# A change to a kernel

A Trainium2 kernel in raw Bass. Each change is traced through the code before it is run; then its result is given, and at the end why.

## The inputs

From the reference program:

~~~python
D_MODEL = 1024
BATCH = 1
SEQ = 2048
DEPTH = 1
CHUNK = 64
Q_BLOCK = 128
A_HEADS = 4
A_DH = D_MODEL // 16
B_HEADS = 8
B_DH = D_MODEL // 16
IDX_HEADS = 16
IDX_DH = 64
TOPK_MAX = 256
D_FF = 4 * D_MODEL
EPS = 1e-6
D_MIX = A_HEADS * 2 * A_DH + B_HEADS * B_DH
IN_SIZES = (A_HEADS * 2 * A_DH, A_HEADS * 2 * A_DH, A_HEADS * 2 * A_DH,
            B_HEADS * B_DH, B_DH, B_DH,
            IDX_HEADS * IDX_DH, IDX_DH, IDX_HEADS)
N_IN = sum(IN_SIZES)
kernel_name = "hybrid_diffattn_dsa_adaln_block"
_drawn_inputs = setup_inputs
def setup_inputs(seed: int = 0) -> dict:
    key = jax.random.key(seed)
    ks = jax.random.split(key, 16)
    nrm = jax.random.normal
    f32 = jnp.float32
    return {
        "x": nrm(ks[0], (BATCH, SEQ, D_MODEL), f32),
        "c": nrm(ks[1], (BATCH, D_MODEL), f32),
        "norm1_g": 1.0 + 0.02 * nrm(ks[2], (DEPTH, D_MODEL), f32),
        "norm2_g": 1.0 + 0.02 * nrm(ks[3], (DEPTH, D_MODEL), f32),
        "w_ada": nrm(ks[4], (DEPTH, D_MODEL, 6 * D_MODEL), f32) * D_MODEL ** -0.5,
        "b_ada": 0.02 * nrm(ks[5], (DEPTH, 6 * D_MODEL), f32),
        "w_in": nrm(ks[6], (DEPTH, D_MODEL, N_IN), f32) * D_MODEL ** -0.5,
        "lam_q1": 0.1 * nrm(ks[7], (DEPTH, A_DH), f32),
        "lam_k1": 0.1 * nrm(ks[8], (DEPTH, A_DH), f32),
        "lam_q2": 0.1 * nrm(ks[9], (DEPTH, A_DH), f32),
        "lam_k2": 0.1 * nrm(ks[10], (DEPTH, A_DH), f32),
        "subln_g": 1.0 + 0.02 * nrm(ks[11], (DEPTH, 2 * A_DH), f32),
        "w_out": nrm(ks[12], (DEPTH, D_MIX, D_MODEL), f32) * D_MIX ** -0.5,
        "w_ff1": nrm(ks[13], (DEPTH, D_MODEL, D_FF), f32) * D_MODEL ** -0.5,
        "w_ff2": nrm(ks[14], (DEPTH, D_FF, D_MODEL), f32) * D_FF ** -0.5,
        "final_g": 1.0 + 0.02 * nrm(ks[15], (D_MODEL,), f32),
    }
def setup_inputs(seed=0):
    import zlib
    import numpy as np
    out = dict(_drawn_inputs(seed))
    spreads = {}
    factors = {'norm2_g': 10.555,
     'lam_q1': 37.576,
     'lam_k1': 59.432,
     'lam_q2': 33.307,
     'lam_k2': 53.107,
     'subln_g': 7.725,
     'final_g': 7.947}
    for name, (base, spread) in spreads.items():
        noise = np.random.default_rng([zlib.crc32(name.encode()), seed]).standard_normal(out[name].shape)
        drawn = base * np.exp(spread * noise) if base else spread * noise
        out[name] = __import__('jax').numpy.asarray(drawn.astype(out[name].dtype))
    for name, factor in factors.items():
        out[name] = (out[name] * factor).astype(out[name].dtype)
    return out
~~~

## The kernel

This version passes the check below. Parts that the changes do not touch are left out, as marked.

~~~python
import math
from contextlib import ExitStack
import concourse.bass as bass
from concourse import mybir
F32 = mybir.dt.float32
F32R = mybir.dt.float32r
I32 = mybir.dt.int32
U8 = mybir.dt.uint8
I8 = mybir.dt.int8
ALU = mybir.AluOpType
ACT = mybir.ActivationFunctionType
AX = mybir.AxisListType
P = 128
SEQ = 2048
DM = 1024
KT = DM // P
FF = 4 * DM
NB = SEQ // P
GT = 512
NG = SEQ // GT
DH = 64
A_HEADS, B_HEADS, I_HEADS = 4, 8, 16
N_IN = 3280
CT = (N_IN + P - 1) // P
LAST_COLS = N_IN - (CT - 1) * P
R_AQ, R_AK, R_AV, R_BQ, R_BK, R_BV, R_IQ, R_IK, R_IW = 0, 512, 1024, 1536, 2048, 2112, 2176, 3200, 3264
# ... lines 27 to 33 left out
TOPK_ROUNDS = 24
SHIFT_EXP = -12.0 * math.log(2.0)
SCH = 1024
QU = 3
# ... lines 38 to 41 left out
INDEX_TILES = list(range(R_IQ // P, CT))
SPLIT = 12
def bc(ap, n=P):
    return ap.partition_broadcast(n)
class Scratch:
    def __init__(self, nc):
        def t(name, shape):
            return nc.dram_tensor("dram_" + name, shape, F32, kind="Internal").ap()
        self.proj_hi = t("proj_hi", [CT * P, SEQ])
# ... lines 51 to 57 stand in the diff
        self.h2 = t("h2", [SEQ, DM])
        self.aop = t("aop", [7, FF // 2, SEQ // 2])
# ... lines 60 to 62 left out
        def sb(name, shape, dt=F32):
            return ctx.enter_context(nc.sbuf_tensor(name, shape, dt))
        self.ident = sb("ident", [P, P])
        self.cols = sb("cols", [P, 4, KT])
        self.neg_lam = sb("neg_lam", [P, 1])
def index_projection(nc, keep, scr, x, w_in, ht_hi, ht_lo, xt_first, ada_first, lamt, w_early, c, norm1_g, norm2_g, w_ada, b_ada,
# ... lines 69 to 78 left out
    TG = GT // P
    EV = 2
    WS = 3
    PB = 3
# ... lines 83 to 88 left out
    with ExitStack() as ctx:
        def sb(name, shape, dt=F32):
            return ctx.enter_context(nc.sbuf_tensor(name, shape, dt))
        def sem(name):
            return ctx.enter_context(nc.semaphore(name))
# ... lines 94 to 111 left out
        w_hi = sb("w_hi", [P, WS, KT, P], F32R)
        w_lo = sb("w_lo", [P, WS, KT, P], F32R)
        ev_hi = sb("ev_hi", [P, EV, GT], F32R)
        ev_lo = sb("ev_lo", [P, EV, GT], F32R)
        scale = sb("scale", [P, 1])
        tps = ctx.enter_context(nc.psum_tensor("tps", [P, 4, GT], F32))
        ps = ctx.enter_context(nc.psum_tensor("ps", [P, PB, GT], F32))
# ... lines 119 to 133 left out
        s_wlo = sem("s_w_lo")
        s_mm = sem("s_products")
        s_ehi = sem("s_evac_hi")
        s_elo = sem("s_evac_lo")
        s_st = [sem(f"s_stored{n}") for n in range(EV)]
# ... lines 139 to 144 left out
        s_id = sem("s_ident")
# ... lines 146 to 150 left out
        s_vt = sem("s_vectors_turned")
# ... lines 152 to 172 left out
        with nc.Block(no_gpsimd_drain=True) as block:
# ... lines 174 to 211 left out
            def _(sp):
                sp.dma_start(ccol[:], c.rearrange("o (p k) -> p (o k)", k=KT)).then_inc(s_c, 16)
                for at, e in enumerate(FIRST_CHUNKS):
                    if at == 2:
                        sp.dma_start(xt(0)[:], x_view[0]).then_inc(s_x[0], 16)
                    for h in range(2):
                        sp.dma_start(ada_in(at, h), ada_view[:, h * KH:(h + 1) * KH, e * GT:(e + 1) * GT]
                                     ).then_inc(s_ada[at][h], 16)
                for i in (1, 2):
                    tile = INDEX_TILES[i]
                    sp.dma_start(raw(i), w_view[:, :, tile * P:(tile + 1) * P]).then_inc(s_we[i - 1], 16)
                sp.dma_start(xt(1)[:], x_view[1]).then_inc(s_x[1], 16)
                for n, (i, g) in enumerate(order):
                    if n % EARLY == 0 and n // EARLY + 2 < NG:
                        sp.wait_ge(s_tp, KT * (n // EARLY + 1))
                        sp.dma_start(xt(n // EARLY)[:], x_view[n // EARLY + 2]).then_inc(s_x[n // EARLY % 2], 16)
                    sp.wait_ge(s_elo, n + 1)
                    row = INDEX_TILES[i] * P
                    for part, dst in ((ev_hi, scr.proj_hi), (ev_lo, scr.proj_lo)):
                        sp.dma_start(dst[row:row + P, g * GT:(g + 1) * GT],
                                     part[:, n % EV, :].bitcast(F32)).then_inc(s_st[n % EV], 16)
                sp.wait_ge(s_gr, 1)
                sp.dma_start(scr.gates.rearrange("n (k p) -> (n k) p", p=P), grow[:]).then_inc(s_gate, 16)
                for slot in range(EV):
                    sp.wait_ge(s_st[slot], 32 * (len(order) // EV))
                sp.wait_ge(s_gate, 16)
# ... lines 238 to 454 left out
            def _(pe):
# ... lines 456 to 493 left out
                for n, (i, g) in enumerate(order):
# ... lines 495 to 500 left out
                    if i < EARLY:
                        if g == 0:
                            pe.wait_ge(s_wlo, i + 1)
                        unit(n, i, g)
                        part = i - 1 if g == 0 else i
                        if g + 1 < NG and part in (0, 1):
                            turn(g + 1, part)
# ... lines 508 to 515 stand in the diff
        self.kind, self.engine, self.cost, self.key = kind, engine, cost, key
        self.after, self.end, self.of = list(after), None, None
        self.block, self.k, self.head, self.c = (fields.get(x) for x in ("block", "k", "head", "c"))
# ... lines 519 to 524 stand in the diff
        streams[stream].append(job)
        return job
    freed, n = [], 0
    for k, b in enumerate(range(2, NB)):
# ... lines 529 to 548 left out
        for r in range(TOPK_ROUNDS):
# ... lines 550 to 553 left out
            last = put(chain, Step("judge", "DVE", 0.4, where, [last], block=b, k=k, r=r, on_act=on_act,
                                   last=(r + 1) % 8 == 7))
# ... lines 556 to 574 stand in the diff
                mm.of = put("evac_lo", Step("evac_lo", "DVE", 0.75, 50 + where, [evac], tile=tile, g=g, n=m))
                mm.of.n_lo = n_lo
# ... lines 577 to 580 left out
    plan, at = [], {name: 0 for name in streams}
# ... lines 582 to 585 left out
        after = list(job.after)
# ... lines 587 to 612 left out
        _, name, job, begin = best
        at[name] += 1
        job.end = clock[job.engine] = begin + job.cost
# ... lines 616 to 620 left out
    for job in plan:
        if job.kind in ("start", "judge"):
            marks[job.k % 2] += 1
        if job.kind in ("start", "judge", "count", "mask"):
            job.marks = marks[job.k % 2]
    return plan, streams
def indexing(nc, keep, scr, w_in, ht_hi, ht_lo):
    w_view = w_in[0].rearrange("(k p) e -> p k e", p=P)
    plan, streams = indexing_plan()
    units = []
    for job in streams["index"]:
        if job.unit == len(units):
# ... lines 633 to 639 stand in the diff
        def sem(name):
            return ctx.enter_context(nc.semaphore(name))
# ... lines 642 to 645 left out
        ident_r = sb("ident_r", [I_HEADS, I_HEADS], F32R)
# ... lines 647 to 651 left out
        w_hi = sb("r_w_hi", [P, 2, KT, P], F32R)
        w_lo = sb("r_w_lo", [P, 2, KT, P], F32R)
        ev_hi = sb("r_ev_hi", [P, 2, GT], F32R)
        ev_lo = sb("r_ev_lo", [P, 2, GT], F32R)
        scale = sb("r_scale", [P, len(REST_TILES)])
        steps = sb("steps", [P, 2, TOPK_ROUNDS])
        tk = sb("tk", [P, 2, 8])
        sps = ctx.enter_context(nc.psum_tensor("isps", [P, 2, SCH], F32))
        ps = ctx.enter_context(nc.psum_tensor("r_ps", [P, 4, GT], F32))
        s_k = sem("s_ki_in")
        s_iwt = sem("s_iw_in")
        s_id = sem("s_ident_r")
# ... lines 664 to 672 left out
        s_mst = [sem(f"s_mask_stored{n}") for n in range(2)]
        s_kept = [sem(f"s_rank_kept{n}") for n in range(3)]
# ... lines 675 to 677 left out
        s_wlo = sem("s_rest_w_lo")
        s_mm = sem("s_rest_products")
        s_ehi = sem("s_rest_evac_hi")
        s_elo = sem("s_rest_evac_lo")
        s_st = [sem(f"s_rest_stored{n}") for n in range(2)]
        s_sc = sem("s_rest_scales")
        TK_NT, TK_N, TK_G, TK_R, TK_LO, TK_HI, TK_NEED, TK_T = range(8)
        with nc.Block(no_gpsimd_drain=True) as block:
            @block.sync
            def _(sp):
                def load_unit(n):
                    b, head, _ = units[n]
                    if n >= IQU:
                        sp.wait_ge(s_qk, units[n - IQU][2])
                    row = R_IQ + head * DH
                    for dst, src in ((q_hi, scr.proj_hi), (q_lo, scr.proj_lo)):
                        view = src[row:row + 2 * DH, b * P:(b + 1) * P].rearrange("(m p) q -> p m q", p=DH)
                        for r in range(2):
                            sp.dma_start(dst[r * DH:(r + 1) * DH, n % IQU].bitcast(F32), view).then_inc(s_q[n % IQU], 16)
                load_unit(0)
                for r, src in enumerate((scr.proj_hi, scr.proj_lo)):
                    sp.dma_start(ki[r * DH:(r + 1) * DH].bitcast(F32), src[R_IK:R_IK + DH, :]).then_inc(s_k, 16)
                for dst, src in ((w_hi, scr.proj_hi), (w_lo, scr.proj_lo)):
                    sp.dma_start(dst[0:I_HEADS].rearrange("h s k c -> h (s k c)").bitcast(F32),
                                 src[R_IW:R_IW + I_HEADS, :]).then_inc(s_iwt, 16)
                for n in range(1, len(units)):
                    load_unit(n)
            @block.gpsimd
            def _(pool):
                def load_w(i):
                    tile = REST_TILES[i]
                    if i:
                        pool.wait_ge(s_wlo, i)
                    pool.dma_start(w_raw[:], w_view[:, :, tile * P:(tile + 1) * P]).then_inc(s_w, 16)
                load_w(0)
# ... lines 713 to 723 stand in the diff
                        for part, dst in ((ev_hi, scr.proj_hi), (ev_lo, scr.proj_lo)):
                            pool.dma_start(dst[job.tile * P:(job.tile + 1) * P, job.g * GT:(job.g + 1) * GT],
                                           part[:, job.n % 2, :].bitcast(F32)).then_inc(s_st[job.n % 2], 16)
# ... lines 727 to 732 left out
                    elif job.kind == "keep":
                        pool.wait_ge(s_acc, job.n)
                        length = P * (job.block + 1)
                        pool.dma_start(scr.ranks[job.block - SPLIT, :, 0:length],
                                       ranks[job.k % 3][:, 0:length]).then_inc(s_kept[job.k % 3], 16)
# ... lines 738 to 748 stand in the diff
                pe.wait_ge(s_iwt, 32)
                for n in range(2, NB):
# ... lines 751 to 756 left out
                for job in plan:
                    if job.kind == "score":
# ... lines 759 to 765 left out
                        for a in range(0, job.width, GT):
                            b = min(a + GT, job.width)
                            for part, q in enumerate((q_hi, q_lo)):
                                mm = nc.tensor.matmul(sps[:, job.n % 2, a:b], q[:, job.unit % IQU, job.head % 2, :],
                                                      ki[:, job.c * SCH + a:job.c * SCH + b],
                                                      start=part == 0, stop=part == 1)
# ... lines 772 to 792 stand in the diff
            def _(act):
                nc.scalar.activation(ident_r[:], keep.ident[0:I_HEADS, 0:I_HEADS], ACT.Copy).then_inc(s_id, 1)
                for job in plan:
                    if job.kind == "relu":
                        act.wait_ge(s_qk, job.n + 1)
                        if job.n >= 2:
                            act.wait_ge(s_acc, job.n - 1)
                        nc.scalar.activation(spare[:, job.n % 2, 0:job.width], sps[:, job.n % 2, 0:job.width],
                                             ACT.Relu).then_inc(s_relu, 1)
                    elif job.kind == "count" and job.on_act:
                        length, q = P * (job.block + 1), job.k % 2
                        act.wait_ge(s_thr[q], job.marks)
                        if job.r == 0 and job.k >= 2:
                            act.wait_ge(s_mst[q], 16 * (job.k // 2))
                        nc.scalar.activation(below[:, q, 0:length].bitcast(I8), ranks[job.k % 3][:, 0:length], ACT.Sign,
                                             bias=tk[:, q, TK_NT:TK_NT + 1],
                                             accum_out=tk[:, q, TK_N:TK_N + 1]).then_inc(s_cnt[q], 1)
                    elif job.kind == "split":
                        act.wait_ge(s_w, 16 * (job.n + 1))
# ... lines 812 to 830 stand in the diff
                step = [0]
# ... lines 832 to 848 left out
                for job in plan:
# ... lines 850 to 919 left out
                    elif job.kind == "lo":
                        dve.wait_ge(s_whi, job.n + 1)
                        nc.vector.tensor_tensor(w_lo[:, job.n % 2], w_raw[:], w_hi[:, job.n % 2].bitcast(F32),
                                                ALU.subtract).then_inc(s_wlo, 1)
# ... lines 924 to 989 stand in the diff
RING = 4
def output_mlp(nc, keep, scr, late, block, done, x, subln_g, w_out, w_ff1, w_ff2, final_g, out):
# ... lines 992 to 994 left out
    HF = FF // 2
# ... lines 996 to 999 left out
    PAIRS = HF // (2 * P)
# ... lines 1001 to 1004 left out
    with ExitStack() as ctx:
        def sb(name, shape, dt=F32):
            return ctx.enter_context(nc.sbuf_tensor(name, shape, dt))
        def sem(name):
            return late.enter_context(nc.semaphore(name))
        with ExitStack() as one:
            def sb1(name, shape, dt=F32):
                return one.enter_context(nc.sbuf_tensor(name, shape, dt))
# ... lines 1013 to 1066 left out
        s_in = [sem(f"s_mix_in{n}") for n in range(2)]
# ... lines 1068 to 1128 left out
        def steps(eng, step, weights=None, early=None):
# ... lines 1130 to 1768 left out
            def add(ii, t):
                dve.wait_ge(c_bk, NT * ii + t + 1)
                def from_bank(dst, src, done=False):
                    ins = nc.vector.tensor_tensor(total[:, dst, t, :], ps[:, t], total[:, src, t, :], ALU.add)
                    if done:
                        ins.then_inc(c_ev, 1)
                if ii == 1:
                    dve.wait_ge(c_x, t + 1)
                    from_bank(B_Z, B_X, True)
                elif ii == 2:
                    from_bank(B_Y, B_X)
                    dve.wait_ge(c_ev, t + 1)
                    from_bank(B_Z, B_Z, True)
                elif ii == 3:
                    from_bank(B_X, B_X, True)
                elif ii == 4:
                    dve.wait_ge(c_ev, NT + t + 1)
                    from_bank(B_W, B_Z)
                    from_bank(B_Y, B_Y, True)
                elif ii == 5:
                    dve.wait_ge(c_pa, t + 1)
                    from_bank(B_Z, B_Z, True)
                elif ii == 6:
                    dve.wait_ge(c_pa, NT + t + 1)
                    from_bank(B_Y, B_Y, True)
# ... lines 1794 to 1949 left out
    def __init__(self, kind, engine, cost, key, group=None, after=(), score=None, **fields):
        self.kind, self.engine, self.cost, self.key, self.group = kind, engine, cost, key, group
        self.after, self.score, self.end = list(after), score, None
        self.n = self.relu = self.turn = self.read = self.marks = self.n_unit = None
        self.what, self.block, self.head = fields.get("what"), fields.get("block"), fields.get("head")
# ... lines 1955 to 1957 left out
        self.r, self.first, self.tiles = fields.get("r"), fields.get("first"), fields.get("tiles")
        self.of, self.pv, self.on_act = fields.get("of"), fields.get("pv"), fields.get("on_act")
        self.slot, self.reader = fields.get("slot"), None
class Group:
    def __init__(self, block, g, n):
        self.block, self.g, self.n, self.sparse, self.heads, self.tiles = block, g, n, g >= 2, [], block + 1
# ... lines 1964 to 1971 left out
    units, groups, masks, reads = 0, [], {}, {}
    last_read = last_combine = None
    def add(stream, job):
        streams[stream].append(job)
        return job
# ... lines 1977 to 1980 left out
    kept, last = {}, None
    for i in range(SPLIT, NB):
        length, size, where = P * (i + 1), P * (i + 1) / SCH, 6 * i - 18.0
# ... lines 1984 to 1994 left out
        kept[i] = add("keep", Job("keep", "Q", 4.0, where, None, [last], block=i, length=length))
# ... lines 1996 to 2070 left out
    for job in streams["turned"]:
        job.reader = reader[job.slot - PT] if job.slot >= PT else None
    return streams
def attention_plan():
    streams = attention_streams()
    plan, by_number, turns = [], [], []
    clock = dict(PE=0.0, ACT=0.0, DVE=0.0, Q=0.0)
    unit_of, unit_left, unit_end = {}, [], []
    at = {name: 0 for name in streams}
    total = {}
    for job in streams["score"]:
# ... lines 2082 to 2084 left out
        after = list(job.after)
# ... lines 2086 to 2095 left out
        elif job.kind in ("turn", "back") and len(turns) >= TR:
            after.append(turns[-TR].of)
        elif job.kind in ("turned", "backed"):
# ... lines 2099 to 2123 left out
        _, name, job, begin = best
        at[name] += 1
        job.end = clock[job.engine] = begin + job.cost
# ... lines 2127 to 2135 left out
        elif job.kind in ("turn", "back"):
            job.turn = len(turns)
            turns.append(job)
        elif job.kind in ("turned", "backed"):
# ... lines 2140 to 2143 left out
    for job in plan:
        if job.kind in ("start", "judge"):
            marks += 1
        if job.kind in ("start", "judge", "count", "mask"):
# ... lines 2148 to 2162 left out
        if job.kind in ("combine", "sums"):
# ... lines 2164 to 2166 left out
    for job in plan:
        if job.kind == "turn":
# ... lines 2169 to 2175 stand in the diff
    for job in plan:
        if job.kind == "score" and job.n_unit > seen:
            seen = job.n_unit
            row = {"sparse": R_BQ, "map1": R_AQ}[job.what]
            head = job.head * (2 if job.what == "map1" else 1)
# ... lines 2181 to 2186 stand in the diff
        def sem(name):
            return late.enter_context(nc.semaphore(name))
# ... lines 2189 to 2195 left out
        ka = sb("ka", [P, 2 * A_HEADS, SEQ], F32R)
# ... lines 2197 to 2204 left out
        steps = sb("steps2", [P, TOPK_ROUNDS])
        tk = sb("tk2", [P, 8])
        stat = sb("stat", [P, 8, 4])
        rinv = sb("rinv", [P, 8])
        fac = sb("fac", [P, 2])
# ... lines 2210 to 2216 stand in the diff
        s_negm = sem("s_maxima")
        s_exp = sem("s_exps")
# ... lines 2219 to 2224 left out
        s_mst = sem("s_mix_stored")
# ... lines 2226 to 2230 left out
        s_id = sem("s_stacked")
        s_rank = sem("s_rank_in")
        s_thr = sem("s_threshold")
        s_cnt = sem("s_counted")
# ... lines 2235 to 2240 stand in the diff
                row, b, _ = units[n]
                if n >= QU:
                    sp.wait_ge(s_qk, units[n - QU][2])
                for dst, src in ((q_hi, scr.proj_hi), (q_lo, scr.proj_lo)):
                    view = src[row:row + 4 * DH, b * P:(b + 1) * P].rearrange("(m p) q -> p m q", p=DH)
                    for r in range(2):
# ... lines 2247 to 2281 stand in the diff
                if job.kind == "fetch":
                    if job.block > SPLIT:
                        pool.wait_ge(s_mask, job.block - SPLIT)
# ... lines 2285 to 2293 left out
                elif job.kind == "backed" or job.kind == "out" and not g.sparse:
# ... lines 2295 to 2298 left out
                        pool.wait_ge(s_oe, g.n + 1)
                        col, width = g.g * 2 * P, 2 * P
# ... lines 2301 to 2306 stand in the diff
                    length = P * (asked + 1)
                    pool.dma_start(chosen[:, 0:length],
                                   scr.masks[asked, :, 0:length]).then_inc(s_cl, 16)
                    asked += 1
            assert asked == NB
# ... lines 2312 to 2321 stand in the diff
                    if unit > seen:
                        seen = unit
                        pe.wait_ge(s_q[unit % QU], 64 * (unit // QU + 1))
# ... lines 2325 to 2335 stand in the diff
                                                  keys[:, job.c * SCH + a:job.c * SCH + b],
                                                  start=n == 0, stop=n == 1)
                    mm.then_inc(s_qk, 1)
# ... lines 2339 to 2354 left out
                elif job.kind == "pv":
                    g = job.group
                    pe.wait_ge(s_te, job.of.turn + 1)
                    if job.first == 0 and g.n:
                        pe.wait_ge(s_oe, g.n)
# ... lines 2360 to 2365 stand in the diff
                                                  pt[:, slot, at * 2 * P:(at + 1) * 2 * P],
# ... lines 2367 to 2376 left out
                elif job.kind == "back":
# ... lines 2378 to 2385 left out
                                              start=True, stop=True)
# ... lines 2387 to 2392 stand in the diff
            for job in plan:
# ... lines 2394 to 2399 left out
                elif job.kind == "count" and job.on_act:
                    act.wait_ge(s_thr, job.marks)
                    nc.scalar.activation(tie[:, 0:job.length].bitcast(I8), rank[:, 0:job.length], ACT.Sign,
# ... lines 2403 to 2408 stand in the diff
                    width = job.tiles * 2 * P
                    nc.scalar.activation(pt[:, job.slot % PT, 0:width], tps[:, job.of.turn % TR, 0:width],
                                         ACT.Copy).then_inc(s_te, 1)
# ... lines 2412 to 2437 left out
        def _(dve):
# ... lines 2439 to 2453 left out
            for job in plan:
# ... lines 2455 to 2511 left out
                elif job.kind == "bias":
# ... lines 2513 to 2515 left out
                    else:
                        dve.wait_ge(s_cl, 16 * (b - SPLIT + 1))
                    nc.vector.scalar_tensor_tensor(out=bias[:, b % 2, 0:n], in0=chosen[:, 0:n], scalar=-BIG,
# ... lines 2519 to 2524 stand in the diff
                        if job.what == "map2":
# ... lines 2526 to 2565 left out
        stores = [job.group.block for job in plan
                  if job.kind == "backed" or job.kind == "out" and not job.group.sparse]
# ... lines 2568 to 2577 left out
        self.s_mst, self.first_mix, self.mix = s_mst, first_mix, mix
def hybrid_block(nc, x, c, norm1_g, norm2_g, w_ada, b_ada, w_in, lam_q1, lam_k1, lam_q2, lam_k2,
                 subln_g, w_out, w_ff1, w_ff2, final_g, out):
    scr = Scratch(nc)
    with ExitStack() as ctx:
        keep = Keep(nc, ctx)
        first = nc.free_semaphores[0]
        with ExitStack() as over:
            over.enter_context(nc.sbuf_tensor("first_high_group", [P, KT, GT], F32))
            w_early = over.enter_context(nc.sbuf_tensor("w_early", [P, 2, KT, P], F32))
            over.enter_context(nc.sbuf_tensor("before_last_group", [P, 2 * KT * GT - 2 * KT * P - 4 * DH], F32))
            lamt = over.enter_context(nc.sbuf_tensor("lamt", [P, 4, DH], F32))
            xt_first = over.enter_context(nc.sbuf_tensor("xt_first", [P, GT // P, DM], F32))
            over.enter_context(nc.sbuf_tensor("first_low_group", [P, KT, GT], F32))
            ada_first = over.enter_context(nc.sbuf_tensor("ada_first", [P, 3, KT, GT], F32))
        with ExitStack() as inner:
            ht_hi = inner.enter_context(nc.sbuf_tensor("ht_hi", [P, NG, KT, GT], F32R))
# ... lines 2595 to 2608 stand in the diff
def kernel(**inputs):
# ... lines 2610 to 2622 left out
~~~

## The check

Each version is built for the chip and then run in the instruction-level simulator with its race detector on. The run must end, and the outputs must be finite and agree with the reference within bounds. A version can fail by a data race, a semaphore race, a deadlock, NaN or inf, wrong values, a read of memory that it has not written, or a refusal by the build. The simulator fills memory that was never written with NaN and refuses most reads of bytes that still belong to an earlier tile.

## Change 1, to the kernel above

~~~diff
--- before.py
+++ after.py
@@ -51,7 +51,7 @@
         self.proj_lo = t("proj_lo", [CT * P, SEQ])
         self.gates = t("gates", [2, DM])
         self.mix = t("mix", [SEQ, DM])
-        self.av = t("av", [A_HEADS * 2 * DH, SEQ])
+        self.av = t("av", [SEQ, A_HEADS * 2 * DH])
         self.masks = nc.dram_tensor("dram_masks", [NB, P, SEQ], U8, kind="Internal").ap()
         self.ranks = t("ranks", [NB - SPLIT, P, SEQ])
         self.x1 = t("x1", [SEQ, DM])
@@ -508,8 +508,10 @@
                     else:
                         pe.wait_ge(s_wlo, i + 1)
                         unit(n, i, g)
-REST_TILES = list(range(INDEX_TILES[0]))
-FULL_TILES = range(R_AV // P, R_AV // P + 4)
+VALUE_TILES = list(range(R_AV // P, R_AV // P + 4))
+OTHER_TILES = [tile for tile in range(R_IQ // P) if tile not in VALUE_TILES]
+REST_TILES = OTHER_TILES[0:4] + VALUE_TILES + OTHER_TILES[4:]
+PAIRS = [n for n in range(len(REST_TILES)) if REST_TILES[n] in VALUE_TILES[0::2]]
 IQU = 2
 class Step:
     def __init__(self, kind, engine, cost, key, after=(), **fields):
@@ -519,6 +521,8 @@
         self.width, self.unit, self.r, self.on_act = (fields.get(x) for x in ("width", "unit", "r", "on_act"))
         self.n, self.tile, self.g, self.part = (fields.get(x) for x in ("n", "tile", "g", "part"))
         self.chunks, self.last, self.marks, self.n_lo = fields.get("chunks"), fields.get("last"), None, None
+def read_through(i):
+    return 4 * (i + (2 if i in PAIRS else 1))
 def indexing_streams():
     streams = dict(index=[], relu=[], add=[], chain0=[], chain1=[], keep=[], split=[], lo=[], mm=[], evac=[], evac_lo=[])
     def put(stream, job):
@@ -556,19 +560,24 @@
         freed.append(put(chain, Step("mask", "DVE", 1.2 + 6.6 * size, k + 1.5, [last], block=b, k=k)))
     units = []
     n_lo = 0
+    los = {}
     for i, tile in enumerate(REST_TILES):
-        before = [units[4 * (i - 1) - 1]] if i >= 2 else []
+        before = [units[read_through(i - 2) - 1]] if i >= 2 else []
         split = put("split", Step("split", "ACT", 1.05, 100 + i - 1.5, before, tile=tile, n=i))
-        lo = put("lo", Step("lo", "DVE", 1.25, 100 + i - 1.5, [split], tile=tile, n=i))
-        for g in range(NG):
-            m = 4 * i + g
-            full = tile in FULL_TILES
-            where = 100 + i + g / NG
+        los[i] = put("lo", Step("lo", "DVE", 1.25, 100 + i - 1.5, [split], tile=tile, n=i))
+        if i in PAIRS:
+            continue
+        first, weights = (i - 1, [los[i - 1], los[i]]) if i - 1 in PAIRS else (i, [los[i]] if i in los else [])
+        steps = 4 * (i + 1 - first)
+        for g in range(steps):
+            m = 4 * first + g
+            full = tile in VALUE_TILES
+            where = 100 + first + 4 * g / steps / NG * (i + 1 - first)
             for k in range(KT):
-                mm = put("mm", Step("mm", "PE", 0.68, where + k / 40, [lo] + ([units[m - 4].of] if m >= 4 else []),
-                                    tile=tile, g=g, part=k, n=m))
+                mm = put("mm", Step("mm", "PE", 0.68, where + k / 40, weights + ([units[m - 4].of] if m >= 4 else []),
+                                    tile=REST_TILES[first], g=g, part=k, n=m))
             evac = put("evac", Step("evac", "ACT", 0.6, 50 + where, [mm] + ([units[m - 2].of] if m >= 2 else []),
-                                    tile=tile, g=g, n=m))
+                                    tile=REST_TILES[first], g=g, n=m))
             mm.of = evac
             if not full:
                 n_lo += 1
@@ -633,7 +642,8 @@
             units.append([job.block, job.head, 0])
         units[job.unit][2] = job.n + 1
     evacs = streams["evac"]
-    stores = [sum(1 if e.tile in FULL_TILES else 2 for e in evacs[:n + 1] if e.n % 2 == n % 2) for n in range(len(evacs))]
+    last_stores = []
+    stores = [sum(1 if e.tile in VALUE_TILES else 2 for e in evacs[:n + 1] if e.n % 2 == n % 2) for n in range(len(evacs))]
     with ExitStack() as ctx:
         def sb(name, shape, dt=F32):
             return ctx.enter_context(nc.sbuf_tensor(name, shape, dt))
@@ -713,11 +723,13 @@
                 stored = [0, 0]
                 kept = [0, 0, 0]
                 for job in plan:
-                    if job.kind == "evac" and job.tile in FULL_TILES:
+                    if job.kind == "evac" and job.tile in VALUE_TILES:
                         pool.wait_ge(s_ehi, job.n + 1)
-                        row = (job.tile - FULL_TILES[0]) * P
-                        pool.dma_start(scr.av[row:row + P, job.g * GT:(job.g + 1) * GT],
-                                       ev_hi[:, job.n % 2, :].bitcast(F32)).then_inc(s_st[job.n % 2], 16)
+                        row = (job.tile - VALUE_TILES[0]) * P
+                        tok = slice(job.g * 2 * P, (job.g + 1) * 2 * P)
+                        pool.dma_start(scr.av[tok, row:row + 2 * P].rearrange("(t p) e -> p t e", p=P),
+                                       ev_hi[:, job.n % 2, :].bitcast(F32).rearrange("p (t e) -> p t e", t=2)
+                                       ).then_inc(s_st[job.n % 2], 16)
                         stored[job.n % 2] += 1
                     elif job.kind == "evac_lo":
                         pool.wait_ge(s_elo, job.n_lo)
@@ -738,11 +750,9 @@
                         kept[job.k % 3] += 1
                     if job.kind == "lo" and job.n + 1 < len(REST_TILES):
                         load_w(job.n + 1)
-                for n in range(2):
-                    pool.wait_ge(s_st[n], 16 * stored[n])
-                    pool.wait_ge(s_mst[n], 16 * ((SPLIT - 2) // 2))
-                for n in range(3):
-                    pool.wait_ge(s_kept[n], 16 * kept[n])
+                last_stores.extend([(s_st[n], 16 * stored[n]) for n in range(2)])
+                last_stores.extend([(s_mst[n], 16 * ((SPLIT - 2) // 2)) for n in range(2)])
+                last_stores.extend([(s_kept[n], 16 * kept[n]) for n in range(3)])
             @block.tensor
             def _(pe):
                 pe.wait_ge(s_id, 1)
@@ -772,21 +782,32 @@
                         mm.then_inc(s_qk, 1)
                     elif job.kind == "mm":
                         i = job.n // 4
+                        first = i - 1 if i - 1 in PAIRS else i
                         if job.part == 0:
                             if job.g == 0:
-                                pe.wait_ge(s_wlo, i + 1)
+                                pe.wait_ge(s_wlo, i + (2 if i in PAIRS else 1))
                             if job.n == 0:
                                 pe.wait_ge(s_iw, 1)
                             if job.n >= 4:
                                 before = evacs[job.n - 4]
-                                if before.tile in FULL_TILES:
+                                if before.tile in VALUE_TILES:
                                     pe.wait_ge(s_ehi, job.n - 3)
                                 else:
                                     pe.wait_ge(s_elo, streams["mm"][before.n * KT + KT - 1].of.n_lo)
-                        for m, (a, b) in enumerate(((w_hi, ht_hi), (w_hi, ht_lo), (w_lo, ht_hi))):
-                            mm = nc.tensor.matmul(ps[:, job.n % 4, :], a[:, i % 2, job.part, :], b[:, job.g, job.part, :],
-                                                  start=job.part == 0 and m == 0, stop=job.part == KT - 1 and m == 2,
-                                                  skip_group_check=True)
+                        if first in PAIRS:
+                            t, g = job.part // 4, job.g * 2 * P // GT
+                            tok = slice((job.g * 2 + t) * P % GT, (job.g * 2 + t) * P % GT + P)
+                            for k in range(job.part % 4 * 2, job.part % 4 * 2 + 2):
+                                for m, (a, b) in enumerate(((ht_hi, w_hi), (ht_lo, w_hi), (ht_hi, w_lo))):
+                                    mm = nc.tensor.matmul(ps[:, job.n % 4, t * 2 * P:(t + 1) * 2 * P], a[:, g, k, tok],
+                                                          b[:, 0:2, k, :], start=k == 0 and m == 0,
+                                                          stop=k == KT - 1 and m == 2, skip_group_check=True)
+                        else:
+                            for m, (a, b) in enumerate(((w_hi, ht_hi), (w_hi, ht_lo), (w_lo, ht_hi))):
+                                mm = nc.tensor.matmul(ps[:, job.n % 4, :], a[:, i % 2, job.part, :],
+                                                      b[:, job.g, job.part, :],
+                                                      start=job.part == 0 and m == 0, stop=job.part == KT - 1 and m == 2,
+                                                      skip_group_check=True)
                         if job.part == KT - 1:
                             mm.then_inc(s_mm, 1)
             @block.scalar
@@ -812,19 +833,19 @@
                         if job.n == 0:
                             act.wait_ge(s_iwp, 1)
                         if job.n >= 2:
-                            act.wait_ge(s_mm, 4 * (job.n - 1))
+                            act.wait_ge(s_mm, read_through(job.n - 2))
                         nc.scalar.activation(w_hi[:, job.n % 2], w_raw[:], ACT.Copy).then_inc(s_whi, 1)
                     elif job.kind == "evac":
                         act.wait_ge(s_mm, job.n + 1)
                         if job.n >= 2:
                             act.wait_ge(s_st[job.n % 2], 16 * stores[job.n - 2])
-                        if job.tile in FULL_TILES:
+                        if job.tile in VALUE_TILES:
                             e = nc.scalar.activation(ev_hi[:, job.n % 2, :].bitcast(F32), ps[:, job.n % 4, :], ACT.Copy)
                         else:
                             if job.n == 0:
                                 act.wait_ge(s_sc, 2)
                             e = nc.scalar.activation(ev_hi[:, job.n % 2, :], ps[:, job.n % 4, :], ACT.Copy,
-                                                     scale=scale[:, job.n // 4:job.n // 4 + 1])
+                                                     scale=scale[:, job.tile:job.tile + 1])
                         e.then_inc(s_ehi, 1)
             @block.vector
             def _(dve):
@@ -924,66 +945,10 @@
                     elif job.kind == "evac_lo":
                         dve.wait_ge(s_ehi, job.n + 1)
                         nc.vector.scalar_tensor_tensor(out=ev_lo[:, job.n % 2, :], in0=ps[:, job.n % 4, :],
-                                                       scalar=scale[:, job.n // 4:job.n // 4 + 1],
+                                                       scalar=scale[:, job.tile:job.tile + 1],
                                                        in1=ev_hi[:, job.n % 2, :].bitcast(F32),
                                                        op0=ALU.mult, op1=ALU.subtract).then_inc(s_elo, 1)
-def values(nc, keep, scr, late, block, va, vb):
-    TG = GT // P
-    with ExitStack() as ctx:
-        def sb(name, shape, dt=F32):
-            return ctx.enter_context(nc.sbuf_tensor(name, shape, dt))
-        def sem(name):
-            return late.enter_context(nc.semaphore(name))
-        sb("before_bias", [P, 57, GT])
-        av = sb("av_t", [P, 2, 4, GT])
-        sb("two_rows_of_probs", [P, 2, SEQ])
-        bv = sb("bv_t", [DH, 2, 2, GT], F32R)
-        ident_r = sb("ident_v", [DH, DH], F32R)
-        ps = ctx.enter_context(nc.psum_tensor("v_psum", [P, 4, GT], F32))
-        ps2 = ctx.enter_context(nc.psum_tensor("w_psum", [P, 4, GT], F32))
-        s_in = [sem(f"s_v_in{n}") for n in range(2)]
-        s_id = sem("s_ident_r")
-        s_mm = sem("s_v_mm")
-        s_va = sem("s_va")
-        s_vb = sem("s_vb")
-        @block.sync
-        def _(sp):
-            for g in range(NG):
-                if g >= 2:
-                    sp.wait_ge(s_mm, (g - 1) * TG)
-                tok = slice(g * GT, (g + 1) * GT)
-                sp.dma_start(av[:, g % 2], scr.av[:, tok].rearrange("(c p) t -> p c t", p=P)).then_inc(s_in[g % 2], 16)
-                for part, src in enumerate((scr.proj_hi, scr.proj_lo)):
-                    sp.dma_start(bv[:, g % 2, part].bitcast(F32), src[R_BV:R_BV + DH, tok]).then_inc(s_in[g % 2], 16)
-        @block.scalar
-        def _(act):
-            nc.scalar.activation(ident_r[:], keep.ident[0:DH, 0:DH], ACT.Copy).then_inc(s_id, 1)
-            for n in range(NB):
-                act.wait_ge(s_mm, n + 1)
-                nc.scalar.activation(va[:, n, :], ps[:, n % 4, :], ACT.Copy).then_inc(s_va, 1)
-        @block.vector
-        def _(dve):
-            for n in range(NB):
-                dve.wait_ge(s_mm, n + 1)
-                nc.vector.tensor_copy(vb[:, n, :], ps2[:, n % 4, 0:DH]).then_inc(s_vb, 1)
-        @block.tensor
-        def _(pe):
-            pe.wait_ge(s_id, 1)
-            for n in range(NB):
-                g, t = n // TG, n % TG
-                if t == 0:
-                    pe.wait_ge(s_in[g % 2], 48 * (g // 2 + 1))
-                if n >= 4:
-                    pe.wait_ge(s_va, n - 3)
-                    pe.wait_ge(s_vb, n - 3)
-                tok = slice(t * P, (t + 1) * P)
-                for c in range(4):
-                    nc.tensor.transpose(ps[:, n % 4, c * P:(c + 1) * P], av[:, g % 2, c, tok], keep.ident[:])
-                for part in range(2):
-                    mm = nc.tensor.matmul(ps2[:, n % 4, 0:DH], bv[:, g % 2, part, tok], ident_r[:],
-                                          start=part == 0, stop=part == 1)
-                mm.then_inc(s_mm, 1)
-        return s_va, s_vb
+    return last_stores
 P_A11, P_S2, P_A12, P_S1, P_S3, P_S4, P_A22 = range(7)
 SETS = FF // 2 // P
 WOPS = 8
@@ -2169,7 +2134,7 @@
             for head in job.group.heads:
                 freed[head] = job.turn + 1
     return plan, by_number, freed
-def attention(nc, keep, scr, late, block, va, vb, s_va, s_vb, spent):
+def attention(nc, keep, scr, late, block, va, vb, last_stores, spent):
     plan, by_number, freed = attention_plan()
     units = []
     seen = -1
@@ -2181,6 +2146,9 @@
             units.append([row + head * DH, job.block, 0])
         if job.kind == "score":
             units[job.n_unit][2] = job.n + 1
+    TG = GT // P
+    turned_at = [min(job.n for job in by_number if job.what == "sparse" and job.block == b) for b in range(2)]
+    turned_tiles = [range(0, TG), range(TG, NB)]
     with ExitStack() as ctx:
         def sb(name, shape, dt=F32):
             return ctx.enter_context(nc.sbuf_tensor(name, shape, dt))
@@ -2210,7 +2178,14 @@
         sps = ctx.enter_context(nc.psum_tensor("sps", [P, 2, SCH], F32))
         tps = ctx.enter_context(nc.psum_tensor("tps2", [P, TR, GT], F32))
         ops = ctx.enter_context(nc.psum_tensor("ops2", [P, 2 * P], F32))
-        s_k = [sem(f"s_k_in{n}") for n in range(NG)]
+        s_first = [sem(f"s_first_k_in{n}") for n in range(2 * A_HEADS + 1)]
+        s_k = [sem(f"s_k_in{n}") for n in range(1, NG)]
+        s_va = [sem(f"s_va_in{n}") for n in range(NG)]
+        s_bv = [sem(f"s_bv_in{n}") for n in range(2)]
+        s_idv = sem("s_ident_v")
+        s_settled = sem("s_last_stores_over")
+        s_vt = sem("s_bv_turned")
+        s_vb = sem("s_vb")
         s_q = [sem(f"s_q_in{n}") for n in range(QU)]
         s_qk = sem("s_scores")
         s_sf = sem("s_scores_read")
@@ -2235,6 +2210,8 @@
         s_mask = sem("s_masked")
         s_kept = [sem(f"s_mask_kept{n}") for n in range(2)]
         TK_NT, TK_N, TK_G, TK_R, TK_LO, TK_HI, TK_NEED, TK_T = range(8)
+        ident_r = ka[0:DH, 4, GT:GT + DH]
+        bv = ((ka[0:DH, 5, GT:2 * GT], ka[0:DH, 5, 2 * GT:3 * GT]), (ka[0:DH, 6, GT:SEQ], ka[0:DH, 7, GT:SEQ]))
         @block.sync
         def _(sp):
             def load_unit(n):
@@ -2247,35 +2224,57 @@
                         sp.dma_start(dst[r * DH:(r + 1) * DH, n % QU].bitcast(F32), view).then_inc(s_q[n % QU], 16)
             places = [(ka[:, hm], R_AK + hm * DH) for hm in range(2 * A_HEADS)]
             places += [(kb, R_BK)]
-            def load_keys(dst, row, g):
+            def load_keys(dst, row, g, signal):
                 keys = slice(g * GT, (g + 1) * GT)
                 for r, src in enumerate((scr.proj_hi, scr.proj_lo)):
                     sp.dma_start(dst[r * DH:(r + 1) * DH, keys].bitcast(F32),
-                                 src[row:row + DH, keys]).then_inc(s_k[g], 16)
+                                 src[row:row + DH, keys]).then_inc(signal, 16)
+            def load_bv(n):
+                tok = slice(0, GT) if n == 0 else slice(GT, SEQ)
+                for part, src in enumerate((scr.proj_hi, scr.proj_lo)):
+                    sp.dma_start(bv[n][part].bitcast(F32), src[R_BV:R_BV + DH, tok]).then_inc(s_bv[n], 16)
             def load_chosen(b):
                 if b >= 3:
                     sp.wait_ge(s_bias, b - 2)
                 sp.dma_start(chosen[:, 0:P * (b + 1)], scr.masks[b, :, 0:P * (b + 1)]).then_inc(s_ch, 16)
             load_unit(0)
-            for dst, row in places:
-                load_keys(dst, row, 0)
+            for n in range(A_HEADS):
+                load_keys(*places[n], 0, s_first[n])
+            load_unit(1)
+            for n in range(A_HEADS, 2 * A_HEADS):
+                load_keys(*places[n], 0, s_first[n])
+            sp.wait_ge(s_settled, 1)
+            load_bv(0)
+            load_unit(2)
+            load_keys(*places[-1], 0, s_first[-1])
+            load_bv(1)
             load_chosen(2)
-            pieces = [(dst, row, g) for g in range(1, NG) for dst, row in places]
-            for n in range(1, len(units)):
+            pieces = [(n, dst, row, g) for g in range(1, NG) for n, (dst, row) in enumerate(places)]
+            for n in range(QU, len(units)):
                 load_unit(n)
-                if n <= len(pieces):
-                    load_keys(*pieces[n - 1])
+                if n - QU < len(pieces):
+                    place, dst, row, g = pieces[n - QU]
+                    if g == 1 and place == 4:
+                        sp.wait_ge(s_vt, 2)
+                    load_keys(dst, row, g, s_k[g - 1])
                 b = units[n][1]
                 if b >= 2 and b > units[n - 1][1] and b + 1 < SPLIT:
                     load_chosen(b + 1)
         @block.gpsimd
         def _(pool):
-            pool.dma_reset(spent)
-            pool.sem_clear(spent)
             nc.gpsimd.iota(second[:].bitcast(I32), pattern=[[1, SEQ]], base=P - SEQ - (P - 1),
                            channel_multiplier=0).then_inc(s_io, 1)
             nc.gpsimd.iota(probs[:, 0, 0:P].bitcast(I32), pattern=[[-1, P]], base=-(P - 1),
                            channel_multiplier=2).then_inc(s_io, 1)
+            for signal, count in last_stores:
+                pool.wait_ge(signal, count)
+            pool.sem_inc(s_settled, 1)
+            def load_values(g):
+                pool.dma_start(va[:, g * TG:(g + 1) * TG, :],
+                               scr.av[g * GT:(g + 1) * GT, :].rearrange("(n p) e -> p n e", p=P)).then_inc(s_va[g], 16)
+            load_values(0)
+            pool.dma_reset(spent)
+            pool.sem_clear(spent)
             biased, kept, outs, asked = 1, SPLIT - 1, 0, SPLIT
             for job in plan:
                 g = job.group
@@ -2301,6 +2300,8 @@
                     pool.dma_start(scr.mix[g.block * P:(g.block + 1) * P, col:col + width],
                                    mixst[:, 0:width]).then_inc(s_mst, 16)
                     outs += 1
+                    if outs % 4 == 0 and outs // 4 < NG:
+                        load_values(outs // 4)
                 if asked < NB and kept >= asked and biased >= asked - 1:
                     pool.wait_ge(s_bias, asked - 2)
                     pool.wait_ge(s_kept[asked % 2], 16 * ((asked - SPLIT) // 2 + 1))
@@ -2312,10 +2313,9 @@
         @block.tensor
         def _(pe):
             pe.wait_ge(s_id, 2)
-            pe.wait_ge(s_va, NB)
-            pe.wait_ge(s_vb, NB)
             seen = -1
-            groups = 0
+            groups = 1
+            first_places, valued = set(), 0
             for job in plan:
                 if job.kind == "score":
                     unit = job.n_unit
@@ -2325,11 +2325,27 @@
                     if job.n >= 2:
                         before = by_number[job.n - 2]
                         pe.wait_ge(s_sf, before.read)
+                    if job.n in turned_at:
+                        n = turned_at.index(job.n)
+                        if n == 0:
+                            pe.wait_ge(s_idv, 1)
+                        pe.wait_ge(s_bv[n], 32)
+                        for at in range(len(turned_tiles[n])):
+                            for part in range(2):
+                                mm = nc.tensor.matmul(sps[:, job.n % 2, at * DH:(at + 1) * DH],
+                                                      bv[n][part][:, at * P:(at + 1) * P], ident_r,
+                                                      start=part == 0, stop=part == 1)
+                        mm.then_inc(s_vt, 1)
+                        pe.wait_ge(s_vb, n + 1)
+                    place = 2 * A_HEADS if job.what == "sparse" else 2 * job.head + (job.what == "map2")
+                    if place not in first_places:
+                        first_places.add(place)
+                        pe.wait_ge(s_first[place], 32)
                     keys = kb if job.what == "sparse" else ka[:, 2 * job.head + (job.what == "map2"), :]
                     for a in range(0, job.width, GT):
                         b = min(a + GT, job.width)
                         if (job.c * SCH + a) // GT == groups:
-                            pe.wait_ge(s_k[groups], 16 * 2 * (2 * A_HEADS + 1))
+                            pe.wait_ge(s_k[groups - 1], 16 * 2 * (2 * A_HEADS + 1))
                             groups += 1
                         for n, q in enumerate((q_hi, q_lo)):
                             mm = nc.tensor.matmul(sps[:, job.n % 2, a:b], q[:, unit % QU, job.m, :],
@@ -2360,6 +2376,9 @@
                     for kk in range(job.tiles):
                         kt = job.first + kk
                         slot, at = (job.slot + kk // 2) % PT, kk % 2
+                        if kt // TG == valued:
+                            pe.wait_ge(s_va[valued], 16)
+                            valued += 1
                         if g.sparse:
                             half = kt % 2 * DH
                             mm = nc.tensor.matmul(ops[half:half + DH, 0:2 * P], vb[:, kt, :],
@@ -2387,6 +2406,7 @@
                     tr.then_inc(s_t, 1)
         @block.scalar
         def _(act):
+            nc.scalar.activation(ident_r, keep.ident[0:DH, 0:DH], ACT.Copy).then_inc(s_idv, 1)
             for half in range(2):
                 rows = slice(half * DH, (half + 1) * DH)
                 nc.scalar.activation(stack[rows, :], keep.ident[rows, rows], ACT.Copy).then_inc(s_id, 1)
@@ -2403,6 +2423,8 @@
                                          bias=tk[:, TK_NT:TK_NT + 1],
                                          accum_out=tk[:, TK_N:TK_N + 1]).then_inc(s_cnt, 1)
                 elif job.kind == "turned":
+                    if job.slot == 0:
+                        act.wait_ge(s_settled, 1)
                     act.wait_ge(s_t, job.of.turn + 1)
                     if job.reader:
                         act.wait_ge(s_pv, job.reader.pv + 1)
@@ -2519,6 +2541,12 @@
                                                    in1=table[:, SEQ - n:SEQ], op0=ALU.mult,
                                                    op1=ALU.min).then_inc(s_bias, 1)
                 elif job.kind == "read":
+                    if job.score.n in turned_at:
+                        n = turned_at.index(job.score.n)
+                        dve.wait_ge(s_vt, n + 1)
+                        tiles = turned_tiles[n]
+                        got = sps[:, job.score.n % 2, 0:len(tiles) * DH].rearrange("p (n d) -> p n d", d=DH)
+                        nc.vector.tensor_copy(vb[:, tiles[0]:tiles[-1] + 1, :], got).then_inc(s_vb, 1)
                     dve.wait_ge(s_qk, job.score.n + 1)
                     row = second if job.what == "map2" else probs[:, job.n_head % 4, :]
                     if job.c == 0:
@@ -2595,14 +2623,13 @@
             ht_lo = inner.enter_context(nc.sbuf_tensor("ht_lo", [P, NG, KT, GT], F32R))
             index_projection(nc, keep, scr, x, w_in, ht_hi, ht_lo, xt_first, ada_first, lamt, w_early, c, norm1_g, norm2_g, w_ada, b_ada,
                              lam_q1, lam_k1, lam_q2, lam_k2)
-            indexing(nc, keep, scr, w_in, ht_hi, ht_lo)
+            last_stores = indexing(nc, keep, scr, w_in, ht_hi, ht_lo)
         spent = range(first, nc.free_semaphores[0])
         with ExitStack() as late, nc.Block(no_gpsimd_drain=True) as block:
             with ExitStack() as inner:
                 va = inner.enter_context(nc.sbuf_tensor("va", [P, NB, 512], F32))
                 vb = inner.enter_context(nc.sbuf_tensor("vb", [P, NB, DH], F32))
-                s_va, s_vb = values(nc, keep, scr, late, block, va, vb)
-                done = attention(nc, keep, scr, late, block, va, vb, s_va, s_vb, spent)
+                done = attention(nc, keep, scr, late, block, va, vb, last_stores, spent)
             output_mlp(nc, keep, scr, late, block, done, x, subln_g, w_out, w_ff1, w_ff2, final_g, out)
 _INS = ["x", "c", "norm1_g", "norm2_g", "w_ada", "b_ada", "w_in", "lam_q1", "lam_k1", "lam_q2", "lam_k2",
         "subln_g", "w_out", "w_ff1", "w_ff2", "final_g"]
~~~

### Trace

1. The hunks in order.
 - Scratch: `av` becomes [SEQ, 512].
 - REST_TILES is reordered; VALUE_TILES and PAIRS are new.
 - `read_through` is new, and split, lo, mm and evac jobs follow the pairing.
 - `stores` counts by VALUE_TILES.
 - Pool writes token-major `scr.av`, and its closing waits become the list `last_stores`.
 - PE: a pair branch with `ht` stationary. ACT and DVE: `read_through`, and `scale` indexed by tile.
 - `values` is deleted.
 - Attention gets new semaphores, bv and ident_r inside `ka`, per-place key waits, `s_settled`, `load_values`, and turns through `sps`.
 - The caller passes `last_stores` on.

2. Order and indices. R_IQ//P = 17 and VALUE_TILES = 8..11. REST_TILES = 0,1,2,3,8,9,10,11,4,5,6,7,12..16, 17 entries. PAIRS = [4, 6]. `scale` has 17 columns and the largest tile is 16, so `job.tile` is in bounds. The old index `job.n // 4` equalled the tile, so tile-numbered fills keep their meaning. Lines 832 to 848, which probably hold the fills, are left out.

3. Does the unit numbering hold? i=4 is skipped; i=5 gives first=4, steps=8, m=16..23. i=7 gives m=24..31, and i=8 gives m=32. The last is m=67. `before` for i=5 uses `read_through(3)` = 16, unit 15. For i=6 it uses 4*(4+2) = 24, unit 23, already appended at i=5. For i=7 it is 24; for i=8 it is 32. All exist.

4. Weights overwritten early? Pair 4 and 5 use slots 0 and 1. Split 6 waits `s_mm` 24, after every read of both slots; split 7 does too. PE at n=16 has g=0 and waits `s_wlo` 6; at n=20 g=4, so it needs no wait. n=24 waits 8, n=32 waits 9. Split 5 needs only 16 products, which precede n=16, so no cycle arises. The single `w_raw` is reloaded behind `s_wlo` i in all trips.

5. Pair arithmetic. For g=7, part 4: t=1, group 7*256//512 = 3, tok = 15*128 % 512 = 384..511. Part 4 handles k=0,1 and part 7 handles k=6,7. Output columns are t*256..+256, one bank. The start of t=1 clears the bank's bits, which the Trainium skill's PSUM page says clears bits and not data; t=0 has finished by part 3, so its sum stays. The moving operand `b[:, 0:2, k, :]` is 256 F32R columns, legal. PE waits at part 0 for the evacuation of n-4, which covers both halves.

6. Do the values land correctly? Evacuated columns are (t, e) with e covering tiles 8,9 or 10,11. The store puts tokens g*256.. as (t p) in rows and 256 columns at row 0 or 256. For g=7 tokens 1792..2047 are written. Each pair fills its half of `av`; all [2048, 512] is written. The store count is 1 for VALUE_TILES in both `stores` and pool.

7. Removed waits: what may still be flying at the block end? ACT's evac n waits `16 * stores[n - 2]`, every store so far of that slot. Evac 66 and 67 therefore prove all stores up to n=65. Only n=66,67 (tile 16, columns 1024..2047), masks and ranks may remain. Before `s_settled`, SP reads AQ or BQ units (tiles 0..3 or 12..15) and AK keys of group 0 (tiles 4..7), all proven. BV, BK and masks are read after the wait. The DRAM question closes.

8. What of the SBUF sources of those last stores? They are `r_ev_hi`, `r_ev_lo`, `below` and `ranks`, whose addresses attention may reuse. Writes before `s_settled` include q slots 0 and 1, `ka` group 0, `ident_r`, `stack`, the two iotas, and DVE's first rows. Guarded are q slot 2, `pt` slot 0, bv, kb and va. The allocation order in both functions is left out, so an overlap cannot be shown. The two 64 KiB `ht` tensors lie below the indexing buffers; va (32 KiB), vb (4 KiB) and `ka` (64 KiB) can fit in that span. The iotas remain the less certain access.

9. Clearing. Pool waits every `last_stores` pair before `dma_reset(spent)` and `sem_clear(spent)`. s_mst expects 80 on each of two semaphores, the old number. `s_va` belongs to the later allocation and lies outside `spent`, given that `spent` ends at the then-next free number. The load of values group 0 is in flight across `dma_reset`; the Trainium skill does not say what that call does to it, and the call names only spent semaphores.

10. Bytes inside `ka`. ident_r is place 4, columns 512..575. bv[0] is place 5, columns 512..1535; bv[1] is places 6 and 7, columns 512..2047. SP's first piece touching these is g=1, place 4, behind `s_vt` 2; later places follow on the same issuing engine. `s_vt` is attached to the last turning matmul, and matmuls complete in order by the TensorE page, so all reads are over.

11. Does that wait lock? Place 4 is pieces[4], issued at n=7 after load_unit(7). Four query slices per unit suggest four units per block, so blocks 0 and 1 are units 0..7, already loaded. PE's first sparse score of block 1 needs no later SP load. `load_unit(7)` itself waits only for unit 4's scores.

12. The turn handshake. PE waits `s_sf` for score n-2, fills `sps[:, n%2]`, increments `s_vt`, waits `s_vb`, then scores. DVE copies at read(n) before waiting `s_qk`. A DVE job planned between score(n) and read(n) that needed a later PE job would close a cycle. Those stream orders are partly left out; nothing printed puts one there. Capacity: 12 tiles of 64 columns are 768 of 1024, none crossing a bank, and each start is followed at once by its accumulation.

13. Keys and values. Each `s_first` gets two DMAs, 32. Each `s_k` gets 18 DMAs, 288, matching the wait; 27 pieces run from n=3 to 29. Block 4 begins about unit 16, and g=1 is issued by n=11. `load_values` 1, 2, 3 go at outs 4, 8, 12, before kt reaches 4, 8, 12. PE waits each `s_va` once at kt 0, 4, 8, 12. Sparse pv follows the `s_vb` wait of blocks 0 and 1, so vb is written.

14. Names: `PAIRS` in `output_mlp` is a local and does not alter the module list. PSUM loses `v_psum` and `w_psum` and gains nothing.

15. Weighing: every printed count closes. Remaining doubts are the SBUF reuse before `s_settled` and the handshake's place in the plan; both rest on left-out lines. The riskiest new access is bv and ident_r inside `ka`, closed by `sp.wait_ge(s_vt, 2)`. The forecast is a pass, with a data race as the next likeliest.

Verdict before the run: it passes the check (chance of passing: 71 in 100).

### Result

The version deadlocked.

~~~text
DeadlockException: Deadlock detected!
simulate(): machine quiescent with 17 timeline(s) still parked — deadlock:
  Core 0: ACT waits for PL, PL waits for ACT.
  The program has branches, so an instruction said to be still to come may never run.
  Core 0: ACT is stuck at I-7516 (EventSemaphore, just before kernel.py:837): s_rest_w_in (Sem170) is 112 and must be >= 128. PL I-2924 (DMACopy, kernel.py:721) would add 16, but comes 3 instructions after I-2918, where PL is stuck; 9 more instructions would add to it.
  Core 0: PL is stuck at I-2918 (DMACopy, kernel.py:730): s_rest_evac_hi (Sem174) is 21 and must be >= 22. ACT I-7520 (Activation, kernel.py:843) would add 1, but comes 3 instructions after I-7516, where ACT is stuck; 46 more instructions would add to it.
  Core 0: DVE is stuck at I-9773 (EventSemaphore, just before kernel.py:887): s_relu2 (Sem157) is 104 and must be >= 10
~~~

## Why change 1 failed

Another version passed the same check. Against the failing version:

~~~diff
--- before.py
+++ after.py
@@ -562,7 +562,7 @@
     n_lo = 0
     los = {}
     for i, tile in enumerate(REST_TILES):
-        before = [units[read_through(i - 2) - 1]] if i >= 2 else []
+        before = ([units[read_through(i - 2) - 1]] if i >= 2 else []) + ([los[i - 1]] if i - 1 in los else [])
         split = put("split", Step("split", "ACT", 1.05, 100 + i - 1.5, before, tile=tile, n=i))
         los[i] = put("lo", Step("lo", "DVE", 1.25, 100 + i - 1.5, [split], tile=tile, n=i))
         if i in PAIRS:
@@ -2407,6 +2407,7 @@
         @block.scalar
         def _(act):
             nc.scalar.activation(ident_r, keep.ident[0:DH, 0:DH], ACT.Copy).then_inc(s_idv, 1)
+            act.wait_ge(s_settled, 1)
             for half in range(2):
                 rows = slice(half * DH, (half + 1) * DH)
                 nc.scalar.activation(stack[rows, :], keep.ident[rows, rows], ACT.Copy).then_inc(s_id, 1)
@@ -2423,8 +2424,6 @@
                                          bias=tk[:, TK_NT:TK_NT + 1],
                                          accum_out=tk[:, TK_N:TK_N + 1]).then_inc(s_cnt, 1)
                 elif job.kind == "turned":
-                    if job.slot == 0:
-                        act.wait_ge(s_settled, 1)
                     act.wait_ge(s_t, job.of.turn + 1)
                     if job.reader:
                         act.wait_ge(s_pv, job.reader.pv + 1)
~~~

The message reports a ring of two in-order queues. ACT waits for `s_rest_w_in` 128 = 16*(7+1), so it stands at split 7. 112 means that only loads 0 to 6 have landed. Pool issues load 7 at the plan's lo 6: `if job.kind == "lo" and job.n + 1 < len(REST_TILES)`. Pool is stuck before that, at the evacuation with n = 21, which needs `s_rest_evac_hi` 22. ACT would supply it with I-7520, behind split 7. The plan order was therefore split 7, evac 21, lo 6.

The change permits that order. `read_through(4)` = 4*(4+2) = 24 and `read_through(5)` = 4*(5+1) = 24, so splits 6 and 7 both depend on unit 23. Nothing in the plan places split 7 after lo 6, although one `w_raw` serves both. The old `4 * (i - 1) - 1` gave units 19 and 23, four apart. That spacing protected the order likely through the schedule, since it was no dependency either.

The repair adds `[los[i - 1]]` to each split after the first. Lo 6 then precedes split 7 in every plan, and Pool reaches load 7 without needing anything behind split 7. That cures the fault. The repair also moves ACT's `s_settled` wait ahead of the `stack` writes in attention; that edit touches none of the semaphores in the reported ring. The deciding rule comes from code and message. A chip would hang too: the debugging page of the Trainium skill names unsatisfiable semaphore waits as a cause of hangs.

The trace in hindsight. Step 4 went wrong. It noted that split 6 waits for 24 products and that "split 7 does too". It then closed the buffer with "The single `w_raw` is reloaded behind `s_wlo` i in all trips". That tests only overwriting. It assumed that Pool always reaches the reload, and never asked what Pool must pass first in plan order.

The printed code showed it: split's `before` held only a unit, `lo` depended only on its own split, `load_w(job.n + 1)` hung on the lo job, and Pool's evacuation branch waits `s_ehi`. With equal bounds, split 7 may be planned ahead of both evac 21 and lo 6. Splits 8 and 9 share unit 31 in the same way (not run). Step 3 had computed 24 for both i = 6 and i = 7 and checked only that the unit exists.

Step 12 asked about plan-order cycles, but only in attention. Step 15's "every printed count closes" missed this dependency. The doubt of step 8 about the iotas is answered for this check: the passing version keeps them before the settled wait and ran with the race detector on. The `stack` writes that step 8 also listed as unguarded are behind the wait in that version, so its run does not show whether they were safe before.

To carry over. When a change regroups jobs in a plan emitted onto several in-order queues, check that each job that needs a reload of a single buffer depends, in the plan, on the job at which that reload is issued. Equal release points for two successive users are the place to look.
